# A change to a kernel

A Trainium2 kernel in Tile. Each change is traced through the code before it is run; then its result is given, and at the end why.

## The inputs

From the reference program:

~~~python
D_MODEL = 1024
BATCH = 1
SEQ = 1024
DEPTH = 1
DEC_BATCH = 8
DEC_SEQ = 4
PAST_LEN = 2048
PAGE_SIZE = 128
A_WIDTH = D_MODEL // 4
CONV_W = 3
HEAD_DIM = 64
N_Q = (D_MODEL // 2) // HEAD_DIM
N_KV = 2
Q_PER_KV = N_Q // N_KV
B_WIDTH = N_Q * HEAD_DIM
KV_WIDTH = N_KV * HEAD_DIM
WINDOW = 128
CHUNK = 128
C_GROUPS = 4
C_WIDTH = D_MODEL // 4
C_GDIM = C_WIDTH // C_GROUPS
N_BRANCH = 3
D_FF = 2816
FFN_CONV_W = 3
EPS = 1e-6
NEG = -1e30
SPLITS = (A_WIDTH, A_WIDTH, A_WIDTH, B_WIDTH, KV_WIDTH, KV_WIDTH, C_WIDTH, C_WIDTH, N_BRANCH * D_MODEL)
PROJ_WIDTH = sum(SPLITS)
SPLIT_IDX = tuple(int(s) for s in np.cumsum(SPLITS)[:-1])
kernel_name = 'hybrid_gated_conv_swa_chunkmlp_step'
_drawn_inputs = setup_inputs
def setup_inputs(seed: int = 0) -> dict:
    key = jax.random.key(seed)
    ks = iter(jax.random.split(key, 32))
    f32 = jnp.float32
    nrm = lambda shape, scale: jax.random.normal(next(ks), shape, f32) * scale
    win_rows = min(WINDOW, PAST_LEN)
    return {
        'x_prompt': nrm((BATCH, SEQ, D_MODEL), 1.0),
        'x_sample': nrm((DEC_BATCH, DEC_SEQ, D_MODEL), 1.0),
        'state_conv_a': nrm((DEPTH, DEC_BATCH, CONV_W - 1, A_WIDTH), 1.0),
        'cache_win_k': nrm((DEPTH, DEC_BATCH, win_rows, N_KV, HEAD_DIM), 1.0),
        'cache_win_v': nrm((DEPTH, DEC_BATCH, win_rows, N_KV, HEAD_DIM), 1.0),
        'state_ffn_conv': nrm((DEPTH, DEC_BATCH, FFN_CONV_W - 1, 2 * D_FF), 1.0),
        'w_in': nrm((DEPTH, D_MODEL, PROJ_WIDTH), D_MODEL ** -0.5),
        'conv_a_w': nrm((DEPTH, CONV_W, A_WIDTH), CONV_W ** -0.5),
        'attn_sinks': nrm((DEPTH, N_KV, Q_PER_KV), 1.0),
        'spatial_w': nrm((DEPTH, C_GROUPS, CHUNK, CHUNK), CHUNK ** -0.5),
        'spatial_b': 1.0 + nrm((DEPTH, C_GROUPS, CHUNK), 0.1),
        'g_v': 1.0 + nrm((DEPTH, C_WIDTH), 0.05),
        'w_branch_a': nrm((DEPTH, A_WIDTH, D_MODEL), A_WIDTH ** -0.5),
        'w_branch_b': nrm((DEPTH, B_WIDTH, D_MODEL), B_WIDTH ** -0.5),
        'w_branch_c': nrm((DEPTH, C_WIDTH, D_MODEL), C_WIDTH ** -0.5),
        'w_out': nrm((DEPTH, D_MODEL, D_MODEL), D_MODEL ** -0.5),
        'g_pre_mix': 1.0 + nrm((DEPTH, D_MODEL), 0.05),
        'g_post_mix': 1.0 + nrm((DEPTH, D_MODEL), 0.05),
        'g_pre_ffn': 1.0 + nrm((DEPTH, D_MODEL), 0.05),
        'g_post_ffn': 1.0 + nrm((DEPTH, D_MODEL), 0.05),
        'w_up': nrm((DEPTH, D_MODEL, 2 * D_FF), D_MODEL ** -0.5),
        'conv_ffn_w': nrm((DEPTH, FFN_CONV_W, 2 * D_FF), FFN_CONV_W ** -0.5),
        'conv_ffn_b': nrm((DEPTH, 2 * D_FF), 0.01),
        'w_down': nrm((DEPTH, D_FF, D_MODEL), D_FF ** -0.5),
    }
def setup_inputs(seed=0):
    import zlib
    import numpy as np
    out = dict(_drawn_inputs(seed))
    spreads = {}
    factors = {'attn_sinks': 7.746, 'conv_ffn_b': 7.18}
    for name, (base, spread) in spreads.items():
        noise = np.random.default_rng([zlib.crc32(name.encode()), seed]).standard_normal(out[name].shape)
        drawn = base * np.exp(spread * noise) if base else spread * noise
        out[name] = __import__('jax').numpy.asarray(drawn.astype(out[name].dtype))
    for name, factor in factors.items():
        out[name] = (out[name] * factor).astype(out[name].dtype)
    return out
~~~

## The kernel

This version passes the check below. Parts that the changes do not touch are left out, as marked.

~~~python
from contextlib import ExitStack
import numpy as np
import concourse.bass as bass
import concourse.tile as tile
from concourse import bacc, mybir
from concourse.bass_utils import run_bass_kernel_spmd
from concourse.masks import make_identity
F32 = mybir.dt.float32
F32R = mybir.dt.float32r
AF = mybir.ActivationFunctionType
ALU = mybir.AluOpType
AX = mybir.AxisListType
PSUM = bass.MemoryType.PSUM
DRAM = bass.MemoryType.DRAM
P = 128
D = 1024
SEQ = 1024
NS = 32
T = SEQ + NS
CW = 352
# ... lines 21 to 23 left out
HALO = 2 + SEQ + 8 * 6
# ... lines 25 to 31 left out
NC1 = 8 * 4 + 6 + 32 + 8 + 2
NCST = NC1 + 132 + 44
NCA = 768
def body(tc, i, o):
# ... lines 36 to 38 left out
    with top, tc.manual_schedule(engines={mybir.EngineType.PE}):
        open_pool = lambda st, name, **kw: st.enter_context(tc.tile_pool(name=name, **kw))
        fixed = open_pool(top, "fixed", bufs=1)
        stage = open_pool(top, "stage", bufs=3)
        psA = open_pool(top, "psA", bufs=3, space=PSUM)
        psX = open_pool(top, "psX", bufs=3, space=PSUM)
        dram = open_pool(top, "dram", bufs=1, space=DRAM)
        cst = fixed.tile([P, NCST], F32, name="cst")
        ident = fixed.tile([P, P], F32, name="ident")
        ones = fixed.tile([P, 1], F32, name="ones")
        nhalf = fixed.tile([P, 4], F32, name="nhalf")
        nsink = fixed.tile([P, 10], F32, name="nsink")
        R = fixed.tile([P, T], F32, name="R")
        Y = fixed.tile([P, 16, T], F32R, name="Y")
        M = fixed.tile([P, 8 * T], F32, name="M")
# ... lines 54 to 56 left out
        def take(n):
            nonlocal at
            r = cst[:, at : at + n]
            at += n
            return r
        g_pre, g_post, g_pre_f, g_post_f = (take(8) for _ in range(4))
# ... lines 63 to 66 left out
        sinks = cst[:, at - 10 : at]
        cwf = take(132).rearrange("p (f i) -> p f i", i=3)
        cbf = take(44)
        half = (slice(0, 64), slice(64, 128))
        def cc(c):
            return slice(c * CW, (c + 1) * CW)
        def f32(ap):
            return ap.bitcast(F32)
# ... lines 75 to 81 stand in the diff
            pe.matmul(out, lhsT, rhs, start=start, stop=stop)
        def sample(ap):
            return ap.rearrange("p (b e) -> p b e", e=6)
        def four(ap):
            return ap.rearrange("p (b e) -> p b e", e=4)
        banks = [(psA, "mm")] * 3
        turn = 0
        def bank():
            nonlocal turn
            p, tag = banks[turn % len(banks)]
# ... lines 92 to 96 left out
        def load(ahead):
            while len(raws) < min(ahead, len(plan)):
                src, n, where, eng = plan[len(raws)]
                raw = stage.tile([P, 4, P], F32, name="raw", tag="raw")
                nc.sync.dma_start(raw[:, :n, :], src)
                raws.append(raw)
        def make(ahead):
            load(ahead + 3)
            while len(made) < min(ahead, len(plan)):
                src, n, where, eng = plan[len(made)]
                raw = raws[len(made)]
                raws[len(made)] = None
                if where is None:
                    wh = stage.tile([P, 4, P], F32R, name="wh", tag="wh")
                    wl = stage.tile([P, 4, P], F32R, name="wl", tag="wl")
                else:
                    wh, wl = where
                copy(wh[:, :n, :], raw[:, :n, :])
                sub(wl[:, :n, :], raw[:, :n, :], f32(wh[:, :n, :]), eng)
                made.append((wh, wl))
        def add(src, nk, eng, where=None):
            for k0 in range(0, nk, 4):
                n = min(4, nk - k0)
                w = None if where is None else [t[:, k0 : k0 + n, :] for t in where]
                plan.append((src[:, k0 : k0 + n, :], n, w, eng))
        taken = [0]
        def products(nk, hi, lo, evac, chunks=CHUNKS, cols=cc, pieces=None):
            ps = {}
            for pi, k0 in enumerate(range(0, nk, 4)):
                n = min(4, nk - k0)
                if pieces is None:
                    make(taken[0] + 3)
                    wh, wl = made[taken[0]]
# ... lines 130 to 136 stand in the diff
                    if pi == 0:
                        ps[c] = bank()
                    t = ps[c][:, : cs.stop - cs.start]
                    for k in range(n):
                        first = k0 + k == 0
# ... lines 142 to 145 left out
                    if k0 + n == nk:
                        evac(c, t)
                    yield
        def unit(*args, **kw):
            for _ in products(*args, **kw):
                pass
        def rstd_of(parts, out=None):
            w = parts[0].shape[-1]
            nb = next(n for n in range(-(-w // P), w) if w % n == 0)
            bs = w // nb
            st = aux()[:bs, :nb]
            for j in range(nb):
                for q, p in enumerate(parts):
                    mm(st[:, j : j + 1], p[:, j * bs : (j + 1) * bs], ones, q == 0, q == len(parts) - 1)
            v = fixed.tile([P, 4], F32, name="rs", bufs=4)[:bs, :nb]
            dve.tensor_scalar(v, st, 1.0 / D, EPS, ALU.mult, ALU.add)
            pool.tensor_tensor(v, v, nhalf[:bs, :nb], op=ALU.pow)
            def spread():
                bc = aux()[:, :w]
                for j in range(nb):
                    pe.transpose(bc[:, j * bs : (j + 1) * bs], v[:, j : j + 1].to_broadcast([bs, P]), ident[:bs, :bs])
                if out is not None:
                    copy(out, bc)
                return bc
            return spread
        hs = ExitStack()
        with hs:
            hp = open_pool(hs, "hp", bufs=1)
# ... lines 174 to 176 left out
            vT = M[:, 0:T]
            cvT = M[:, T : 3 * T].rearrange("p (j t) -> p j t", j=2)
            A = [M[:, 3168 + HALO * j : 3168 + HALO * (j + 1)] for j in range(2)]
            Z = M[:, 5316 : 5316 + HALO]
            S = [M[:, 6390 + 1024 * s : 6390 + 1024 * (s + 1)] for s in range(2)]
            with tc.tile_pool(name="pa", bufs=1) as pa, tc.tile_pool(name="psS", bufs=1, space=PSUM) as psS:
                ca = pa.tile([P, NCA], F32, name="ca")
                mask = ca[:, 0:256]
                gv = ca[:, 256:512]
                sb = ca[:, 512:768].rearrange("p (j t) -> p j t", j=2)
                wth = pa.tile([P, 4, P], F32R, name="wth")
                wtl = pa.tile([P, 4, P], F32R, name="wtl")
                wss = pa.tile([NS, 4, NS], F32, name="wss")
# ... lines 190 to 197 left out
                def evac_v(c, ps):
                    tt(vT[:, cc(c)], ps, R[:, cc(c)], ALU.mult)
                    if c == 2:
                        nc.sync.dma_start(o["vx"], vT[:, 896:T])
                def evac_cv(j):
                    def f(c, ps):
                        tt(cvT[:, j, cc(c)], ps, R[:, cc(c)], ALU.mult)
                    return f
                def evac_k(c, ps):
                    kf = A[0][:, cc(c)]
                    tt(kf, ps, R[:, cc(c)], ALU.mult)
                    for g in range(2):
                        own, oth = half[g], half[1 - g]
                        copy(Y[own, 12 + g, cc(c)], kf[own])
                        copy(Y[oth, 12 + g, cc(c)], kf[own])
                        sub(Y[own, 14 + g, cc(c)], kf[own], f32(Y[own, 12 + g, cc(c)]))
                        dve.tensor_copy(Y[oth, 14 + g, cc(c)], f32(Y[own, 14 + g, cc(c)]))
                    if c == 2:
# ... lines 216 to 224 stand in the diff
                            s = 4 * g + j
                            copy(Y[own, s, cc(c)], q[own])
                            sub(Y[oth, s, cc(c)], q[own], f32(Y[own, s, cc(c)]))
                        if c == 2:
                            copy(qs[:, j, :], q[:, 320:352])
                    return f
                def evac_ain(j):
                    def f(c, ps):
                        a = A[j][:, cc(c)]
                        tt(a, ps, R[:, cc(c)], ALU.mult)
                        tt(a, a, R[:, cc(c)], ALU.mult, pool)
                    return f
                def halo_a(j):
                    pool.memset(Z[:, 0:2], 0.0)
                    pool.tensor_copy(sample(Z[:, 1026:HALO])[:, :, 0:2], sta[:, j])
                def evac_ac(j):
                    def f(c, ps):
                        if c < 2:
                            tt(Z[:, 2 + c * CW : 2 + (c + 1) * CW], ps, A[j][:, cc(c)], ALU.mult)
                            return
                        tt(Z[:, 706:1026], ps[:, :320], A[j][:, 704:1024], ALU.mult)
                        tt(sample(Z[:, 1026:HALO])[:, :, 2:6], four(ps[:, 320:352]), four(A[j][:, 1024:1056]), ALU.mult)
                        pool.tensor_copy(cax[:, j, 0:2], Z[:, 1024:1026])
                        pool.tensor_copy(cax[:, j, 2:18].rearrange("p (b i) -> p b i", i=2),
                                         sample(Z[:, 1026:HALO])[:, :, 4:6])
                        z = A[j][:, :CONV]
                        act.activation(z, Z[:, 0:CONV], AF.Identity, scale=cwa[:, j, 0:1])
                        for s in (1, 2):
                            dve.scalar_tensor_tensor(z, Z[:, s : s + CONV], cwa[:, j, s : s + 1], z, ALU.mult, ALU.add)
                        tt(z[:, :SEQ], z[:, :SEQ], R[:, :SEQ], ALU.mult, pool)
                        z = sample(A[j][:, 1026:HALO])[:, :, 0:4]
                        tt(z, z, four(R[:, SEQ:T]), ALU.mult, pool)
# ... lines 257 to 259 left out
                def evac_ab(j):
                    def f(c, ps):
                        lo, hi = c * CW, min((c + 1) * CW, SEQ)
                        z = A[j][:, lo:hi]
                        tt(z, ps[:, : hi - lo], z, ALU.mult)
                        copy(Y[:, 12 + j, lo:hi], z)
                        sub(Y[:, 14 + j, lo:hi], z, f32(Y[:, 12 + j, lo:hi]))
                        if c == 2:
                            z = sample(A[j][:, 1026:HALO])[:, :, 0:4]
                            tt(z, four(ps[:, 320:352]), z, ALU.mult)
                            yh, yl = (four(Y[:, s + j, SEQ:T]) for s in (12, 14))
                            copy(yh, z)
                            sub(yl, z, f32(yh))
                    return f
                def evac_cu(j):
                    def f(c, ps):
                        z = cvT[:, j, cc(c)]
                        tt(z, ps, z, ALU.mult)
                        copy(Y[:, 8 + j, cc(c)], z)
# ... lines 279 to 282 left out
                def values(n):
                    vtr = aux()[:, :128]
                    pe.transpose(vtr, vT[:, n * P : (n + 1) * P], ident)
                    v = vhl(n)
                    src = vtr.rearrange("p (g d) -> p g d", g=2)
                    copy(v[:, :, 0:64], src)
                    sub(v[:, :, 64:128], src, f32(v[:, :, 0:64]))
                def vnorm(src, rows, out, gain):
                    ss = pa.tile([P, 1], F32, name="ssv", bufs=2)[:rows]
                    rs = pa.tile([P, 1], F32, name="rsv", bufs=2)[:rows]
                    act.activation(out, src, AF.Square, accum_out=ss)
                    dve.tensor_scalar(ss, ss, 1.0 / 256, EPS, ALU.mult, ALU.add)
                    pool.tensor_tensor(rs, ss, nhalf[:rows, 0:1], op=ALU.pow)
                    dve.scalar_tensor_tensor(out, src, rs, gain, ALU.mult, ALU.mult)
                def mix(n):
                    blk = slice(n * P, (n + 1) * P)
                    ctr = aux()[:, :256].rearrange("p (j t) -> p j t", j=2)
                    for j in range(2):
                        pe.transpose(ctr[:, j, :], cvT[:, j, blk], ident)
                    vn = cvT[:, :, blk]
                    vnorm(ctr, P, vn, gv.rearrange("p (j t) -> p j t", j=2))
                    vnh = pa.tile([P, 2, P], F32R, name="vnh")
                    vnl = pa.tile([P, 2, P], F32R, name="vnl")
                    copy(vnh, vn)
                    sub(vnl, vn, f32(vnh), pool)
                    yield
                    mx = aux()
                    for p in range(2):
                        r = mx[:, 256 * p : 256 * (p + 1)]
                        mm(r, vnh[:, p, :], wth[:, 2 * p : 2 * p + 2, :], True, False)
                        mm(r, vnl[:, p, :], wth[:, 2 * p : 2 * p + 2, :], False, False)
                        mm(r, vnh[:, p, :], wtl[:, 2 * p : 2 * p + 2, :], False, True)
                    mv = mx.rearrange("p (j h t) -> p j h t", j=2, h=2)
                    for h in range(2):
                        tt(cvT[half[h], :, blk], mv[half[h], :, h, :], sb[half[h]], ALU.add)
                    tt(vn, vn, R[:, blk].unsqueeze(1).to_broadcast([P, 2, P]), ALU.mult, pool)
                def mix_sample():
                    blk = slice(SEQ, T)
                    vtr = aux()[:NS, :384]
                    pe.transpose(vtr[:, 0:128], vT[:, blk], ident)
                    for j in range(2):
                        pe.transpose(vtr[:, 128 * (j + 1) : 128 * (j + 2)], cvT[:, j, blk], ident)
                    copy(vs, vtr[:, 0:128])
                    vnorm(vtr[:, 128:384], NS, vns, gv[:NS])
                    nc.sync.dma_start(o["vns"], vns)
                    yield
                    mx = aux()[:, :128]
                    for p in range(2):
                        mm(mx[:, 64 * p : 64 * (p + 1)], vns[:, 128 * p : 128 * (p + 1)], wss[:, 2 * p : 2 * p + 2, :], True, True)
                    mv = mx.rearrange("p (j h b t) -> p j h b t", j=2, h=2, t=4)
                    for h in range(2):
                        for j in range(2):
                            tt(four(cvT[half[h], j, blk]), mv[half[h], j, h],
                               sb[half[h], j, 0:4].unsqueeze(1).to_broadcast([64, 8, 4]), ALU.add)
                    z = cvT[:, :, blk]
                    tt(z, z, R[:, blk].unsqueeze(1).to_broadcast([P, 2, NS]), ALU.mult, pool)
# ... lines 339 to 341 left out
                def attend(n, jp):
# ... lines 343 to 345 left out
                    sp = psS.tile([P, 4, 256], F32, name="sp")
                    buf = S[turns[0] % 2]
                    turns[0] += 1
                    s = buf[:, : 4 * nk].rearrange("p (j k) -> p j k", j=4)
                    ng, l, es, mx = (pa.tile([P, 4], F32, name=nm, bufs=2) for nm in ("ng", "l", "es", "mx"))
                    for h in range(4):
                        g, j = h // 2, 2 * jp + h % 2
                        q = Y[:, 4 * g + j, blk]
                        mm(sp[:, h, :], q, Y[:, 12 + g, k0 : k0 + 256], True, False)
                        mm(sp[:, h, :], q, Y[:, 14 + g, k0 : k0 + 256], False, True)
                    for h in range(4):
                        dve.tensor_tensor_reduce(s[:, h, :], sp[:, h, :nk], mask[:, 256 - nk :], scale=1.0, scalar=NEG,
                                                 op0=ALU.add, op1=ALU.max, accum_out=mx[:, h : h + 1])
                    pick = lambda ap: two(ap)[:, :, 2 * jp : 2 * jp + 2]
                    dve.scalar_tensor_tensor(two(ng), two(mx), -SCALE, pick(nsink[:, 0:8]), ALU.mult, ALU.min)
                    tt(two(es), two(ng), pick(sink), ALU.add)
                    for h in range(4):
                        act.activation(s[:, h, :], s[:, h, :], AF.Exp, bias=ng[:, h : h + 1], scale=SCALE,
# ... lines 364 to 367 left out
                    for h in range(4):
                        pool.tensor_scalar(s[:, h, :], s[:, h, :], l[:, h : h + 1], 1.0, ALU.mult, ALU.mult)
                    yield
                    nb = nk // P
                    ts = []
                    for kb in range(nb):
# ... lines 374 to 378 left out
                        copy(t[:, 0, :], pt)
                        sub(t[:, 1, :], pt, f32(t[:, 0, :]))
                        ts.append(t)
                    yield
                    yo = aux()
                    for g in range(2):
                        gs = slice(256 * g, 256 * (g + 1))
                        for kb, t in enumerate(ts):
# ... lines 387 to 394 stand in the diff
                    y = y.rearrange("p (j t) -> p j t", j=2)
                    yh, yl = Y[:, 2 * jp : 2 * jp + 2, blk], Y[:, 4 + 2 * jp : 6 + 2 * jp, blk]
                    copy(yh, y)
                    sub(yl, y, f32(yh), pool)
                def attend_sample():
                    kc, vc, ms, s = S[0], S[1], Z[:, :T], vT
# ... lines 401 to 404 left out
                    room = M[:, T : 3 * T]
                    for g in range(2):
                        yield
                        h = half[g]
                        q = qs[h].rearrange("p j t -> p (j t)")
                        for p in range(3):
                            sp = aux()
                            n = 512 if p < 2 else NS
                            keys = kc[h, 512 * p : 512 * (p + 1)] if p < 2 else ks[h]
                            mm(sp[:, :n], q, keys, True, True)
                            tt(s[:, 512 * p : 512 * p + n], sp[:, :n], ms[:, 512 * p : 512 * p + n], ALU.add)
                        ng, l, es, mx = (pa.tile([P, 1], F32, name=nm, bufs=2) for nm in ("ngs", "ls", "ess", "mxs"))
                        dve.reduce_max(mx, s, axis=AX.X)
                        dve.scalar_tensor_tensor(ng, mx, -SCALE, nsink[:, 8 + g : 9 + g], ALU.mult, ALU.min)
                        tt(es, ng, sink_s[:, g : g + 1], ALU.add)
                        act.activation(s, s, AF.Exp, bias=ng, scale=SCALE, accum_out=l)
# ... lines 421 to 423 left out
                        dve.tensor_scalar(s, s, l, None, ALU.mult)
                        yield
                        yo = aux()[0:64, 0:128]
                        for p in range(3):
# ... lines 428 to 433 left out
                            ph = room[:, 512 * (p % 2) : 512 * (p % 2 + 1)]
                            copy(ph[:rows, : nb * P], pt[:rows, : nb * P])
                            yield
                            for b in range(nb):
                                c0 = (4 * p + b) * P + 64 * g
                                v = vc[:, c0 : c0 + 64] if p < 2 else vs[:, 64 * g : 64 * g + 64]
                                mm(yo, v, ph[:rows, b * P : (b + 1) * P], p == 0 and b == 0, p == 2)
                        y = room[h, 1024:1152].rearrange("p (j t) -> p j t", j=4)
                        copy(y, yo.rearrange("p (j t) -> p j t", j=4))
# ... lines 443 to 453 stand in the diff
                for u in range(2, 16):
                    add(win(u), 8, pool)
                for n in range(8):
                    add(win(16 + n), 8, dve)
# ... lines 458 to 460 left out
                    eng = pool if n == 7 else dve
                    add(i["wa"][n], 2, eng)
                    add(i["wc"][n], 2, eng)
                    if n < 7:
                        add(win(24 + n), 8, dve)
                    add(i["wb"][n], 4, eng)
# ... lines 467 to 469 left out
                for _ in range(2):
# ... lines 471 to 476 left out
                    for g0, g1 in DOWN.get(j, ()):
                        for n in range(8):
                            add(i["wd"][n, :, g0:g1, :], g1 - g0, dve)
                lastw = len(plan)
# ... lines 481 to 492 stand in the diff
                def release(spread):
                    spread()
                    for evac, c, ps in held:
                        evac(c, ps)
                    held.clear()
# ... lines 498 to 538 stand in the diff
                sub(wtl, wraw, f32(wth))
                pool.affine_select(wss, wss, pattern=[[0, 4], [1, NS]],
                                   compare_op=ALU.is_ge, fill=0.0, base=0, channel_multiplier=-1)
                def flow(*evacs):
                    for ev in evacs:
                        if ev in halos:
                            halo_a(halos[ev])
                        yield from products(8, Hhi, Hlo, ev)
# ... lines 547 to 553 stand in the diff
                    pass
                ac = [evac_ac(j) for j in range(2)]
                halos = {ac[j]: j for j in range(2)}
                w = flow(evac_q(2), evac_q(3), evac_cv(1), evac_ain(0), ac[0], evac_ain(1), ac[1])
                drawn = 0
                def draw(n):
                    nonlocal drawn
                    while drawn < n:
# ... lines 562 to 597 stand in the diff
                    for _ in range(slots.get(t, 0)):
# ... lines 599 to 606 stand in the diff
                sig = {}
                def evac_g(b):
                    def f(c, ps):
                        s = sig[b, c] = pb.tile([P, CW], F32, name="sig", tag="sig", bufs=11)
                        tt(s, ps, R[:, cc(c)], ALU.mult)
                        act.activation(s, s, AF.Sigmoid)
                    return f
                def evac_y(b, n):
                    def f(c, ps):
                        m = M8[:, n, cc(c)]
                        if b == 0:
# ... lines 618 to 624 stand in the diff
                    gate(0)
                    gate(2)
                    if n == 7:
                        gate(1)
                        make(taken[0] + 3)
                        for c in CHUNKS:
                            for k0, k1 in ((0, 2), (2, 4), (4, 7)):
                                copy(H[:, k0:k1, cc(c)], M8[:, k0:k1, cc(c)])
# ... lines 633 to 638 left out
                for c in CHUNKS:
                    copy(H[:, 7, cc(c)], M8[:, 7, cc(c)])
                    sub(H[:, 15, cc(c)], M8[:, 7, cc(c)], f32(H[:, 7, cc(c)]))
            pcs = ExitStack()
            pc = open_pool(pcs, "pc", bufs=1)
            Yhi, Ylo = (lambda k: Y[:, k, :]), (lambda k: Y[:, 8 + k, :])
            bufs = {}
            def square(n, acc, src, key):
                if n < 2:
                    act.activation(acc[:, n : n + src.shape[1], :], src, AF.Square)
                    return
                if n % 2 == 0:
                    bufs[key] = pc.tile([P, 2, CW], F32, name=key)
                sq = bufs[key]
                act.activation(sq[:, n % 2 : n % 2 + src.shape[1], :], src, AF.Square)
                if n % 2 + src.shape[1] == 2:
                    tt(acc, acc, sq, ALU.add, pool)
            def evac_o(n, acc):
                def f(c, ps):
                    act.activation(M8[:, n, cc(c)], ps, AF.Identity, scale=g_post[:, n : n + 1])
                    if c < 2:
                        square(n, acc, ps.unsqueeze(1), "sq")
# ... lines 661 to 667 stand in the diff
            def operands(n, m):
                for q in range(2):
                    k, x = n + q, m[:, q, :]
                    h, l = (Y[:, k + z, :][:, cc(operands.c)] for z in (0, 8))
                    dve.tensor_scalar(h, x, g_pre_f[:, k : k + 1], None, ALU.mult)
                    dve.scalar_tensor_tensor(l, x, g_pre_f[:, k : k + 1], f32(h), ALU.mult, ALU.subtract)
# ... lines 674 to 694 stand in the diff
                spread()
            steps = []
            for c in CHUNKS:
                acc = pc.tile([P, 2, CW], F32, name="acc") if c < 2 else R[:, cc(2)]
                for n in range(8):
                    unit(8, Hhi, Hlo, evac_o(n, acc), (c,))
                    for step in steps:
                        next(step, None)
                if c < 2:
                    steps.append(chain(c, acc))
            pcs.close()
        rp = open_pool(top, "rp", bufs=1)
# ... lines 707 to 712 left out
        with us:
            up = open_pool(us, "up", bufs=1)
# ... lines 715 to 720 left out
            def evac_u(u):
                def f(c, ps):
                    if c < 2:
                        tt(u[:, 2 + c * CW : 2 + (c + 1) * CW], ps, R[:, cc(c)], ALU.mult)
                        return
                    tt(u[:, 706:1026], ps[:, :320], R[:, 704:SEQ], ALU.mult)
                    tt(sample(u[:, 1026:HALO])[:, :, 2:6], four(ps[:, 320:352]), four(R[:, SEQ:T]), ALU.mult)
# ... lines 728 to 730 left out
            def conv(f, u):
                pool.tensor_copy(fx[:, f, 0:2], u[:, 1024:1026])
                pool.tensor_copy(fx[:, f, 2:18].rearrange("p (b i) -> p b i", i=2), sample(u[:, 1026:HALO])[:, :, 4:6])
                z = up.tile([P, CONV], F32, name="cz", bufs=3)
                act.activation(z, u[:, 0:CONV], AF.Identity, bias=cbf[:, f : f + 1], scale=cwf[:, f, 0:1])
                for s in (1, 2):
                    dve.scalar_tensor_tensor(z, u[:, s : s + CONV], cwf[:, f, s : s + 1], z, ALU.mult, ALU.add)
# ... lines 738 to 741 left out
                    pool.tensor_copy(sample(u[:, 1026:HALO])[:, :, 0:2], sff[:, f])
                return products(8, Yhi, Ylo, evac_u(u), chunks)
            def last_chain():
                c = 2
# ... lines 746 to 760 stand in the diff
                    if n == 0:
                        tt(acc, sq[:, 0:CW], sq[:, CW:], ALU.add, pool)
                    else:
                        tt(acc, acc, sq[:, 0:CW], ALU.add, pool)
                        tt(acc, acc, sq[:, CW:], ALU.add, pool)
                    nc.sync.dma_start(x2d[:, n : n + 2, cc(c)], m)
                    yield
                spread = rstd_of([acc], R[:, cc(2)])
                yield
                spread()
            def rest(z):
                return z[:, SEQ : SEQ + 48].rearrange("p (b e) -> p b e", e=6)[:, :, 2:6]
            def act_pair(j):
# ... lines 774 to 777 left out
                for a, b, h, l in ((za[:, :SEQ], zb[:, :SEQ], yh[:, :SEQ], yl[:, :SEQ]),
                                   (rest(za), rest(zb), four(yh[:, SEQ:T]), four(yl[:, SEQ:T]))):
                    tt(a, a, b, ALU.mult)
                    copy(h, a)
                    sub(l, a, f32(h))
            def down(k0, k1):
                for n in range(8):
                    def evac_d(c, ps):
                        m = M8[:, n, cc(c)]
                        if k0 == 0:
                            copy(m, ps)
# ... lines 789 to 794 left out
            for chunks in ((0, 1), (2,)):
                for j in range(2):
                    for part in range(2):
                        for _ in up_unit(j, part, chunks):
                            at_ += 1
                            next(ends, None)
                            if chunks == (2,) or at_ % 2:
                                next(step, None)
                    if chunks == (2,):
                        act_pair(j)
            for _ in step:
                pass
            for j in range(2, NFF):
                for part in range(2):
                    for _ in up_unit(j, part, CHUNKS):
                        pass
# ... lines 811 to 814 left out
        with tc.tile_pool(name="pl", bufs=1) as pl:
            ends = (0, 400, 800, T)
            def square_l(n, acc, m, eng, w):
                if n == 0:
                    act.activation(acc, m, AF.Square)
                    return
                sq = pl.tile([P, 400], F32, name="esq", bufs=3)[:, :w]
                act.activation(sq, m, AF.Square)
                tt(acc, acc, sq, ALU.add, eng)
# ... lines 824 to 840 stand in the diff
                        tt(m, m, r.unsqueeze(1).to_broadcast([P, k, w]), ALU.mult, eng)
                        tt(m, m, xr, ALU.add, eng)
                    queue = nc.scalar if c == 2 and j == 1 else nc.sync
                    queue.dma_start(o["y"][:, n : n + k, cs], m)
                    yield
            loads = {}
            step = iter(())
            for c in CHUNKS:
                cs = slice(ends[c], ends[c + 1])
                w = cs.stop - cs.start
                acc = pl.tile([P, 400], F32, name="eacc", bufs=2)[:, :w]
                loads[c] = []
                for n, k in ((0, 2), (2, 3), (5, 3)) if c == 2 else ((0, 2), (2, 2), (4, 2), (6, 2)):
                    xr = pl.tile([P, 800], F32, name="exr", bufs=4)[:, : k * w].rearrange("p (k t) -> p k t", k=k)
                    nc.sync.dma_start(xr, x2d[:, n : n + k, cs])
                    loads[c].append((n, k, xr))
                def evac_l(n):
# ... lines 858 to 866 stand in the diff
                         lambda _: cs, lastw + n)
                    next(step, None)
                for _ in step:
                    pass
                step = final(c, cs, acc)
            for _ in step:
                pass
def kernel(x_prompt, x_sample, state_conv_a, cache_win_k, cache_win_v, state_ffn_conv,
# ... lines 875 to 877 left out
    A = np.ascontiguousarray
    f = np.float32
    x = np.concatenate([x_prompt[0], x_sample.reshape(NS, D)], 0)
    ins = {}
    ins["x"] = A(x.reshape(3, CW, 8, P).transpose(0, 3, 2, 1))
    def tiles(w):
        k, n = w.shape
        return A(w.reshape(k // P, P, n // P, P).transpose(2, 1, 0, 3))
# ... lines 886 to 896 left out
    ins["win"] = tiles(np.concatenate(order, 1))
    ins["wa"] = tiles(w_branch_a[0])
    ins["wb"] = tiles(w_branch_b[0][perm])
    ins["wc"] = tiles(w_branch_c[0])
    ins["wo"] = tiles(w_out[0])
    ins["wu"] = tiles(w_up[0])
    ins["wd"] = tiles(w_down[0])
    sk = attn_sinks[0]
    cst = [col(g[0]) for g in (g_pre_mix, g_post_mix, g_pre_ffn, g_post_ffn)]
    cst.append(conv_a_w[0].reshape(3, 2, P).transpose(2, 1, 0).reshape(P, 6))
    cst.append(state_conv_a[0].reshape(8, 2, 2, P).transpose(3, 2, 0, 1).reshape(P, 32))
    cst.append(np.broadcast_to(sk.reshape(1, 8), (P, 8)))
    cst.append(np.repeat(sk.T, 32, axis=0))
    cst.append(conv_ffn_w[0].reshape(3, 44, P).transpose(2, 1, 0).reshape(P, 132))
    cst.append(col(conv_ffn_b[0]))
    ins["cst"] = A(np.concatenate(cst, 1))
# ... lines 913 to 917 left out
    ins["ca"] = A(np.concatenate([mask, gv, sb], 1))
    ins["wst"] = A(spatial_w[0].transpose(2, 0, 1))
    wss = np.zeros((8, 4, 4, 8, 4), f)
    for b in range(8):
        wss[b, :, :, b, :] = spatial_w[0, :, :4, :4].transpose(2, 0, 1)
    ins["wss"] = wss.reshape(NS, 4, NS)
# ... lines 924 to 928 left out
    ins["ms"] = np.where(ok, f(0), f(NEG)).astype(f)
    ck, cv = cache_win_k[0].reshape(8, P, P), cache_win_v[0].reshape(8, P, P)
    ins["kc"] = A(ck.transpose(2, 0, 1).reshape(P, 1024))
    ins["vc"] = A(cv.transpose(1, 0, 2).reshape(P, 1024))
    ins["ck"], ins["cv"] = A(ck), A(cv)
    ins["sff"] = A(state_ffn_conv[0].reshape(8, 2, 44, P).transpose(3, 2, 0, 1))
    outs = {"y": (P, 8, T), "kx": (P, 160), "vx": (P, 160), "cax": (P, 2, 18), "vns": (NS, 256),
            "wk": (8, 124, P), "wv": (8, 124, P), "fx": (P, 44, 18)}
# ... lines 937 to 950 left out
    ca = got["cax"].transpose(2, 1, 0).reshape(18, 256)
# ... lines 952 to 955 left out
~~~

## The check

Each version is built for the chip and then run in the instruction-level simulator with its race detector on. The run must end, and the outputs must be finite and agree with the reference within bounds. A version can fail by a data race, a semaphore race, a deadlock, NaN or inf, wrong values, a read of memory that it has not written, or a refusal by the build. The simulator fills memory that was never written with NaN and refuses most reads of bytes that still belong to an earlier tile. Tile gives a tile its slot at its first write; tiles of one tag take their slots in the order in which the code first writes them, while other ready work may be reordered; a deadlock over slots is found when the kernel is built.

## Change 1, to the kernel above

~~~diff
--- before.py
+++ after.py
@@ -75,7 +75,7 @@
         def copy(out, in_):
             act.activation(out, in_, AF.Copy)
         def tt(out, a, b, op, eng=dve):
-            eng.tensor_tensor(out, a, b, op=op)
+            return eng.tensor_tensor(out, a, b, op=op)
         def sub(out, a, b, eng=dve):
             eng.tensor_tensor(out, a, b, op=ALU.subtract)
         def mm(out, lhsT, rhs, start, stop):
@@ -130,7 +130,7 @@
                     assert plan[taken[0]][1] == n
                     taken[0] += 1
                 else:
-                    make(pieces + pi + 3)
+                    make(pieces + pi + (3 if pieces >= lastw else 1))
                     wh, wl = made[pieces + pi]
                 for c in chunks:
                     cs = cols(c)
@@ -216,9 +216,8 @@
                         copy(ks, kf[:, 320:352])
                         nc.sync.dma_start(o["kx"], A[0][:, 896:T])
                 def evac_q(j):
-                    buf = (A[1], Z)[j % 2]
                     def f(c, ps):
-                        q = buf[:, cc(c)]
+                        q = A[1][:, cc(c)]
                         tt(q, ps, R[:, cc(c)], ALU.mult)
                         for g in range(2):
                             own, oth = half[g], half[1 - g]
@@ -387,8 +386,8 @@
                             v = vhl(n - nb + 1 + kb)[:, g, :]
                             mm(yo[:, gs], v, t[:, 0, gs], kb == 0, False)
                             mm(yo[:, gs], v, t[:, 1, gs], False, kb == nb - 1)
-                    low = buf[0:64, 0:512]
-                    y = buf[:, 512:768]
+                    low = (vT if jp else Z)[0:64, 0:512]
+                    y = (vT if jp else Z)[:, 512:768]
                     copy(low, yo[64:128])
                     for g in range(2):
                         tt(y[half[g]], yo[0:64, 256 * g : 256 * (g + 1)], low[:, 256 * g : 256 * (g + 1)], ALU.add)
@@ -443,11 +442,13 @@
                         copy(Y[h, 0:4, blk], y)
                         sub(Y[h, 4:8, blk], y, f32(Y[h, 0:4, blk]))
                 xs = [M[:, 2816 * c : 2816 * (c + 1)].rearrange("p (k t) -> p k t", k=8) for c in CHUNKS]
-                def load_x(c, k):
-                    nc.sync.dma_start(xs[c][:, k : k + 2, :], i["x"][c, :, k : k + 2, :])
+                def load_x(c, k, n=2):
+                    nc.sync.dma_start(xs[c][:, k : k + n, :], i["x"][c, :, k : k + n, :])
                 nc.scalar.dma_start(cst[:, :NC1], i["cst"][:, :NC1])
                 dve.memset(nhalf, -0.5)
                 dve.memset(ones, 1.0)
+                warm = fixed.tile([P, 4], F32, name="warm")
+                copy(warm, nhalf)
                 make_identity(nc, ident)
                 for u in range(2):
                     add(win(u), 8, dve, [Y[:, 8 + 2 * u + h, 0:1024].rearrange("p (k m) -> p k m", k=8) for h in range(2)])
@@ -481,12 +482,18 @@
                 for n in range(8):
                     add(i["wd"][n, :, LAST:NFF, :], NFF - LAST, pool if n % 2 else dve,
                         [Y[:, 2 + n, 512 * h : 512 * (h + 1)].rearrange("p (k m) -> p k m", k=4) for h in range(2)])
-                load_x(0, 0)
                 load(1)
+                load_x(0, 0, 1)
+                load_x(0, 1, 1)
                 load_x(0, 2)
                 load(2)
                 load_x(0, 4)
                 load_x(0, 6)
+                load(4)
+                for c in (1, 2):
+                    for k in range(0, 8, 2):
+                        load_x(c, k)
+                banks.append((psS, "sp"))
                 held = []
                 def hold(evac):
                     return lambda c, ps: held.append((evac, c, ps))
@@ -498,41 +505,43 @@
                 spread = None
                 for c in CHUNKS:
                     x = xs[c]
-                    room = xs[2] if c == 0 else x
-                    if c:
-                        for k in range(0, 8, 2):
-                            load_x(c, k)
-                    make(4)
+                    pair = lambda ap: ap.rearrange("p (k t) -> p k t", k=2)
+                    room = [x[:, k : k + 2, :] for k in range(0, 8, 2)]
+                    if c == 0:
+                        room = [pair(R[:, 0:704]), pair(ca[:, 0:704]), room[0], room[1]]
+                    make(2 if c == 0 else 4)
                     for k in range(8):
                         act.activation(H[:, k, cc(c)], x[:, k, :], AF.Identity, scale=g_pre[:, k : k + 1])
                         dve.scalar_tensor_tensor(H[:, 8 + k, cc(c)], x[:, k, :], g_pre[:, k : k + 1],
                                                  f32(H[:, k, cc(c)]), ALU.mult, ALU.subtract)
                         if k % 2:
-                            xp, sq = x[:, k - 1 : k + 1, :], room[:, k - 1 : k + 1, :]
-                            if c or k > 4:
+                            xp, sq = x[:, k - 1 : k + 1, :], room[k // 2]
+                            if k > 4:
                                 act.activation(sq, xp, AF.Square)
                             else:
                                 tt(sq, xp, xp, ALU.mult, pool)
                             if k > 1:
-                                tt(room[:, 0:2, :], room[:, 0:2, :], sq, ALU.add, pool if c else dve)
+                                last = tt(room[0], room[0], sq, ALU.add, pool if c and k == 3 else dve)
+                            if c == 2 and k == 3:
+                                behind = last
                     w = products(8, Hhi, Hlo, hold(evac_v), (c,), pieces=0)
+                    next(w)
                     next(w)
                     if spread:
                         release(spread)
-                    for _ in w:
-                        pass
                     w = products(8, Hhi, Hlo, hold(evac_cv(0)), (c,), pieces=2)
                     next(w)
-                    spread = rstd_of([room[:, 0, :], room[:, 1, :]], R[:, cc(c)])
+                    spread = rstd_of([room[0][:, 0, :], room[0][:, 1, :]], R[:, cc(c)])
                     for _ in w:
                         pass
                 taken[0] = 4
-                nc.gpsimd.dma_start(cst[:, NC1:], i["cst"][:, NC1:])
+                wraw = S[0][:, 0:512].rearrange("p (g t) -> p g t", g=4)
+                with tc.issue_after(behind.ins):
+                    nc.gpsimd.dma_start(cst[:, NC1:], i["cst"][:, NC1:])
+                    nc.gpsimd.dma_start(ca, i["ca"])
+                    nc.gpsimd.dma_start(wss, i["wss"])
+                    nc.gpsimd.dma_start(wraw, i["wst"])
                 dve.tensor_scalar_mul(nsink, sinks, -1.0)
-                nc.gpsimd.dma_start(ca, i["ca"])
-                nc.gpsimd.dma_start(wss, i["wss"])
-                wraw = S[0][:, 0:512].rearrange("p (g t) -> p g t", g=4)
-                nc.gpsimd.dma_start(wraw, i["wst"])
                 pool.affine_select(wraw, wraw, pattern=[[0, 4], [1, P]],
                                    compare_op=ALU.is_ge, fill=0.0, base=0, channel_multiplier=-1)
                 copy(wth, wraw)
@@ -547,7 +556,9 @@
                 halos = {}
                 w = flow(evac_k)
                 next(w)
+                next(w)
                 release(spread)
+                banks.pop()
                 for _ in w:
                     pass
                 for _ in flow(evac_q(0), evac_q(1)):
@@ -562,36 +573,34 @@
                         next(w, None)
                         drawn += 1
                 draw(1)
-                prev = mprev = None
-                for a in range(17):
-                    base = 1 + 41 * a / 16
-                    goal = lambda q: min(42, int(base + 41 / 16 * q / 3))
-                    cur = mcur = None
+                live, mixed = {}, {}
+                for a in range(18):
+                    base = 1 + 41 * a / 17
+                    goal = lambda q: min(42, int(base + 41 / 17 * q / 3))
                     if a < 16:
                         n, jp = a % 8, a // 8
-                        cur = attend(n, jp)
-                        next(cur)
+                        live[a] = attend(n, jp)
+                        next(live[a])
                         if not jp:
                             values(n)
                         else:
-                            mcur = mix(n)
-                            next(mcur)
+                            mixed[a] = mix(n)
+                            next(mixed[a])
                     draw(goal(1))
-                    if prev:
-                        next(prev)
+                    if a > 1:
+                        next(live[a - 2], None)
                     draw(goal(2))
-                    if mprev:
-                        next(mprev, None)
+                    if a and a < 17:
+                        next(live[a - 1])
+                    if a - 1 in mixed:
+                        next(mixed[a - 1], None)
                     draw(goal(3))
-                    if prev:
-                        next(prev, None)
-                    prev, mprev = cur, mcur
                 draw(43)
                 ws = attend_sample()
                 next(ws)
                 ms = mix_sample()
                 next(ms)
-                slots = {3: 1, 12: 1, 13: 1, 14: 1, 15: 1, 16: 1, 18: 1, 19: 1, 20: 2, 21: 1, 22: 3}
+                slots = {3: 1, 12: 1, 13: 1, 14: 1, 15: 1, 16: 1, 19: 1, 20: 1, 21: 2, 22: 4}
                 for t, _ in enumerate(flow(evac_cu(0), evac_cu(1), evac_ab(0), evac_ab(1))):
                     if t == 2:
                         next(ms, None)
@@ -599,8 +608,6 @@
                         next(ws, None)
                 for _ in ws:
                     pass
-            nc.gpsimd.dma_start(o["wk"], i["ck"][:, 4:, :])
-            nc.gpsimd.dma_start(o["wv"], i["cv"][:, 4:, :])
             psB = open_pool(top, "psB", bufs=2, space=PSUM)
             banks[:] = [(psA, "mm")] * 3 + [(psB, "mb")] * 2
             with tc.tile_pool(name="pb", bufs=1) as pb:
@@ -618,7 +625,11 @@
                             tt(m, ps, sig[b, c], ALU.mult)
                             return
                         tt(sig[b, c], ps, sig[b, c], ALU.mult)
-                        tt(m, m, sig[b, c], ALU.add, pool)
+                        last = tt(m, m, sig[b, c], ALU.add, pool)
+                        if n == 1 and b == 1 and c == 2:
+                            with tc.issue_after(last.ins):
+                                nc.gpsimd.dma_start(o["wk"], i["ck"][:, 4:, :])
+                                nc.gpsimd.dma_start(o["wv"], i["cv"][:, 4:, :])
                     return f
                 for n in range(8):
                     gate = lambda b: unit(8, Hhi, Hlo, evac_g(b))
@@ -661,7 +672,9 @@
                     elif n == 0:
                         act.activation(acc, ps, AF.Square)
                     else:
-                        sq = pc.tile([P, CW], F32, name="sqs")
+                        if n == 1:
+                            bufs["sq"] = pc.tile([P, 2, CW], F32, name="sq")
+                        sq = bufs["sq"][:, n % 2, :]
                         act.activation(sq, ps, AF.Square)
                         tt(acc, acc, sq, ALU.add, pool)
                 return f
@@ -674,21 +687,27 @@
             def chain(c, acc):
                 rs = pc.tile([P, CW], F32, name="rs")
                 spread = rstd_of([acc[:, 0, :], acc[:, 1, :]], rs)
+                xs = []
+                def load_xr(n):
+                    if n < 8:
+                        xs.append(pc.tile([P, 2, CW], F32, name="xr", bufs=2))
+                        nc.sync.dma_start(xs[-1], i["x"][c, :, n : n + 2, :])
+                load_xr(0)
+                load_xr(2)
                 yield
                 spread()
                 acc2 = pc.tile([P, 2, CW], F32, name="acc2")
-                yield
                 for n in range(0, 8, 2):
-                    xr = pc.tile([P, 2, CW], F32, name="xr")
-                    nc.sync.dma_start(xr, i["x"][c, :, n : n + 2, :])
                     m = M8[:, n : n + 2, cc(c)]
                     tt(m, m, rs.unsqueeze(1).to_broadcast([P, 2, CW]), ALU.mult)
-                    tt(m, m, xr, ALU.add, pool)
+                    tt(m, m, xs[n // 2], ALU.add, pool)
+                    load_xr(n + 4)
                     operands.c = c
                     operands(n, m)
                     square(n, acc2, m, "sq2")
                     nc.sync.dma_start(x2d[:, n : n + 2, cc(c)], m)
                     yield
+                yield
                 yield
                 spread = rstd_of([acc2[:, 0, :], acc2[:, 1, :]], R[:, cc(c)])
                 yield
@@ -746,15 +765,21 @@
                 bx, by, bz = (up.tile([P, CONV], F32, name="cz", bufs=3) for _ in range(3))
                 acc, rs, sq = R[:, cc(2)], by[:, 704:1056], bz[:, 0:704]
                 spread = rstd_of([acc], rs)
+                xs = [b[:, 0:704].rearrange("p (k t) -> p k t", k=2) for b in (bx, by)] * 2
+                def load_xr(n):
+                    if n < 8:
+                        nc.sync.dma_start(xs[n // 2], i["x"][c, :, n : n + 2, :])
+                load_xr(0)
+                load_xr(2)
                 yield
                 spread()
                 yield
                 for n in range(0, 8, 2):
-                    xr = (bx, by)[n // 2 % 2][:, 0:704].rearrange("p (k t) -> p k t", k=2)
-                    nc.sync.dma_start(xr, i["x"][c, :, n : n + 2, :])
+                    xr = xs[n // 2]
                     m = M8[:, n : n + 2, cc(c)]
                     tt(m, m, rs.unsqueeze(1).to_broadcast([P, 2, CW]), ALU.mult)
                     tt(m, m, xr, ALU.add, pool)
+                    load_xr(n + 4)
                     operands.c = c
                     operands(n, m)
                     act.activation(sq.rearrange("p (k t) -> p k t", k=2), m, AF.Square)
@@ -824,17 +849,16 @@
             def final(c, cs, acc):
                 w = cs.stop - cs.start
                 rs = pl.tile([P, 400], F32, name="ers", bufs=2)[:, :w]
+                if c < 2:
+                    yield
                 spread = rstd_of([acc], rs)
                 yield
+                yield
                 bc = spread()
-                if c < 2:
-                    yield
                 for j, (n, k, xr) in enumerate(loads[c]):
                     m = M8[:, n : n + k, cs]
                     if c < 2:
-                        for q in range(k):
-                            z = m[:, q, :]
-                            dve.scalar_tensor_tensor(z, z, g_post_f[:, n + q : n + q + 1], rs, ALU.mult, ALU.mult)
+                        tt(m, m, rs.unsqueeze(1).to_broadcast([P, k, w]), ALU.mult)
                         tt(m, m, xr, ALU.add, pool)
                     else:
                         eng, r = (pool, rs) if j == 0 else (dve, bc)
@@ -858,9 +882,8 @@
                     def f(_, ps):
                         m = M8[:, n, cs]
                         tt(m, ps, m, ALU.add)
-                        square_l(n, acc, m, dve if c == 2 else pool, w)
-                        if c == 2:
-                            act.activation(m, m, AF.Identity, scale=g_post_f[:, n : n + 1])
+                        square_l(n, acc, m, dve, w)
+                        act.activation(m, m, AF.Identity, scale=g_post_f[:, n : n + 1])
                     return f
                 for n in range(8):
                     unit(NFF - LAST, lambda k: act_slot(LAST + k)[0], lambda k: act_slot(LAST + k)[1], evac_l(n), (c,),
~~~

### Trace

1. The diff, in order:
 - `tt` returns its instruction.
 - `products` with `pieces` makes fewer weight pieces ahead.
 - `evac_q` uses only `A[1]`.
 - `attend` puts `low` and `y` in `Z` or `vT` instead of `buf`.
 - `load_x` gains a count, and a `warm` tile is added.
 - All x loads move ahead of the chunk loop, and `banks` gains `(psS, "sp")`.
 - The chunk loop puts its squares in `R`, `ca` and `x`. It calls `next(w)` twice on the `evac_v` product before `release` and drops the drain.
 - Constants are loaded under `issue_after(behind.ins)`.
 - The k product gets two `next`s, and `banks.pop()` follows.
 - The attention pipeline is one stage deeper, and `slots` changes.
 - The `wk`/`wv` copies move.
 - `sqs` joins tag `sq`, and x prefetch enters `chain` and `last_chain`.
 - `final` and `evac_l` move the gain into ScalarE.

2. `tt` returning a value alters no caller. `warm` is written by `copy(warm, nhalf)` after `dve.memset(nhalf, -0.5)`, so its source exists. ScalarE may read and write SBUF. Both close.

3. Do the weights arrive in time? At `pieces=0`, `pi=0`, `make(1)` provides `made[0]`. At `pi=1`, `make(2)` provides `made[1]`. For `pieces=2` the counts are 3 and 4. Each index lies below its count. The last phase passes `lastw + n`, so it keeps 3 ahead.

4. PSUM space: `psA` takes 3 banks and `psX` 3. The `psS` tile of [P,4,256] fp32 is 4 KiB, or 2 banks. The total is 8, and the borrowed "sp" tag adds none.
 Bank turns: v0 and cv0 take psA, v1 takes psA, cv1 takes psS. Then v2 and cv2 take psA, k0 takes psA, k1 takes psS. With cv1 released in chunk 2, the k1 slot is free. `banks.pop()` precedes the k2 request, whose psA slot is freed by an earlier `release`. No slot cycle appears. The allocation lines of `bank` are left out, so nothing further is claimed about them.

5. Scratch of chunk 0: `room` is `R[:, 0:704]`, `ca[:, 0:704]` and two pairs of `x`. `NCA` is 768, so the second fits. The fourth square writes `x[:, 2:4, :]` at k=7, after k=2 and k=3 were consumed. The third square writes `x[:, 0:2, :]` at k=5, also after its readers. The real `ca` load comes later and writes the same tile, so Tile orders it. This closes. Two facts carry forward: `R[:, 352:704]` holds chunk 0's square sums, and `R[:, 704:1056]` is touched by none of these lines.

6. How far do two `next(w)` calls run? `products(8, ...)` loops `k0` over 0 and 4, with one chunk. The first `next` does k0=0 with n=4; 4 is not 8, so it yields. The second does k0=4. Now `k0 + n == nk`, so `evac(c, t)` runs before the `yield`. Lines 142 to 145 are left out; might they contain a further yield? The driver answers: seven evacuations over three chunks are bounded by `min(42, ...)`, and 7 × 3 × 2 = 42, so there are exactly two yields per chunk of an 8-tile product. The dropped drain also fits that count.

7. What does that evac do? It is `hold(evac_v)`, which appends `(evac_v, c, ps)` to `held`. Immediately afterwards, `release(spread)` runs `spread()` and then every member of `held`. Before the change, only one `next` preceded `release`, so the current chunk's v was not yet in the list.

8. By hand for chunk 0: `spread` is None, so no release occurs. `held` becomes v0, cv0, and `spread` targets `R[:, 0:352]`.
 Chunk 1: two `next`s make `held` v0, cv0, v1. `spread()` writes `R[:, 0:352]` only. The loop then runs `tt(vT[:, cc(c)], ps, R[:, cc(c)], ALU.mult)` for c=1 and reads `R[:, 352:704]`. Those bytes hold chunk 0's square sums; the rstd for chunk 1 is requested only later, by `rstd_of(..., R[:, cc(c)])`. The result is finite and wrong, and `held.clear()` prevents a second evacuation.

9. Chunk 2: `held` is cv1, v2. `spread()` writes `R[:, 352:704]`. `evac_v(2, ps)` reads `R[:, 704:1056]`. Who wrote those bytes? Chunk 0's scratch ends at column 704, the two spreads end at 352 and 704, and the chunk 2 spread runs only after `next(w)` twice in the k flow. No printed writer precedes it. Could Tile delay the reader until that later write? Its dependencies follow the traced order: the later write waits on this read, not the reverse. So the multiply meets the simulator's NaN fill and writes NaN into `vT[:, 704:1056]`. With c == 2 it also starts the DMA of `vT[:, 896:T]` to `o["vx"]`, an output.

10. Does the k flow repeat this? `flow(evac_k)` uses three chunks; its first two yields are k0=0 for chunks 0 and 1, with no evac. `release` there is sound, although v2 is already gone from `held`.

11. Attention scratch: `Z[:, 0:768]` serves jp=0. The last such attend, a=7, ends in iteration 9, before draw 25 starts `halo_a(0)` (goal(1) is 23 there). `vT[:, 0:768]` serves jp=1; its first third stage is at a=10, after `values(7)`. `mix_sample` reads columns 1024 to 1055, which are outside. `S[a % 2]` is reused two attends later, after the second stage read it. These close.

12. Later hunks: the `xr` prefetch has bufs=2 and asks for slot n+4 after the reader of slot n is issued. `last_chain` reloads `bx` and `by` at columns 0:704, while `rs` lies at 704:1056. In `final`, the gain is applied after `square_l`, then the product with `rs`; `spread()` fills `rs` first. These close.

13. Weighing: the early v evacuation occurs on every schedule, because it is fixed by trace order. Chunk 1 gives finite wrong values, seen only by an end comparison. Chunk 2 multiplies by never-written bytes of `R`, which is a G-type cause. The stated mechanism fills such bytes with NaN rather than refusing the read, so the forecast is NaN on the way to `vT` and `vx`.

Verdict before the run: it produces NaN or inf (chance of passing: 3 in 100).

### Result

The version read memory that it had not written, or went out of bounds.

~~~text
RuntimeError: Attempt to read data for sbuf tensor R_76 (id: 11) accessed memory that's uninitialized
~~~

## Trying a fix

Step 9 found this: `R_76` is the tile `R`, and its uninitialized bytes are columns 704 to 1055. Step 8's chunk 1 slip shares the cause. `release` must evacuate only the older v and cv pair, which keeps the two `next(w)` calls and mends both chunks.

~~~diff
--- before.py
+++ after.py
@@ -500,7 +500,7 @@
                 def release(spread):
                     spread()
-                    for evac, c, ps in held:
+                    for evac, c, ps in held[:2]:
                         evac(c, ps)
-                    held.clear()
+                    del held[:2]
                 spread = None
                 for c in CHUNKS:
~~~

The releases now take v0 and cv0, then v1 and cv1, then v2 and cv2, each after the spread that fills its columns of `R`. By step 4's turns, v1 keeps the third `psA` slot until chunk 2, before k0 asks for it, and cv1 frees `psS` before k1, so no slot cycle should appear. A second fault hidden later, in the deeper attention pipeline or the left-out lines, remains the main risk. Chance of passing: 88 in 100.

The patched version passed the check.

The run confirms that the order of releases was the fault; the patched version was not run on a chip. The patch cures it: `held[:2]` leaves the newest v for the next `release`, and both `next(w)` calls stay. It gives up no part of the change, but relies on `held` listing v and cv in pairs.

## Why change 1 failed

The rule that decides the case is that a version can fail by a read of memory that it has not written; the check lists this failure, and the message shows that the simulator refused the read. The order of events comes from the code. Before the change a single `next(w)` preceded `release`, so the current v product had not reached `hold` and only the older pair was evacuated.

On a chip (not run), v for chunks 1 and 2 would be scaled by wrong or leftover bytes, and `o["vx"]` would receive them, so the harm is real.

The trace in hindsight. The trace had the cause right but the symptom wrong. Steps 6 to 9 decided it: two yields end the product, and the release then covers the newest v.

Step 9 is false in "the multiply meets the simulator's NaN fill and writes NaN": the read was refused, so no such write occurred. Step 13 is false in "fills such bytes with NaN rather than refusing the read". Step 12 misplaces the gain: the changed code applies it in `evac_l`, after `square_l`, and not in `final`.

Step 6 met left-out lines but tied the yield count to 7 × 3 × 2 = 42. Step 4 left `bank` open; the patched version keeps these bank turns and passes. The message names no columns. That `R[:, 704:1056]` had no earlier writer follows from the printed writes to `R`, together with the patched version, which only postpones the v evacuations of chunks 1 and 2 and passes. Chunk 1's wrong scaling is gone with the same patch.

To carry over. When a change advances a generator one step further before a deferred release, list which entries the deferred list then holds and check that every range which each one reads already holds its intended value by that point. A range that was never written is refused at the read here, while one holding older scratch of the same tile gives wrong values.
